# A change to a kernel

A Trainium2 kernel in Tile. Each change is traced through the code before it is run; then its result is given, and at the end why.

## The inputs

From the reference program:

~~~python
D_MODEL = 1024
BATCH = 1
SEQ = 1024
DEPTH = 1
D_MIX = D_MODEL
SC_WIDTH = D_MIX // 4
SC_GROUPS = 4
SC_KERNEL = 3
GDN_WIDTH = D_MIX // 2
GDN_HEADS = 4
GDN_HEAD_DIM = GDN_WIDTH // GDN_HEADS
GDN_CONV = 4
GDN_CHUNK = 64
SB_WIDTH = D_MIX - SC_WIDTH - GDN_WIDTH
SB_HEADS = 4
SB_HEAD_DIM = SB_WIDTH // SB_HEADS
SB_BLOCK = 128
D_FF = 256 * ((8 * D_MODEL // 3 + 255) // 256)
FFN_CONV = 3
NORM_EPS = 1e-6
SPLIT_SIZES = (SC_WIDTH, SC_WIDTH, SC_WIDTH,
               GDN_WIDTH, GDN_WIDTH, GDN_WIDTH, GDN_WIDTH, GDN_HEADS, GDN_HEADS,
               SB_WIDTH, SB_WIDTH, SB_WIDTH)
D_IN_PROJ = 3 * SC_WIDTH + 4 * GDN_WIDTH + 2 * GDN_HEADS + 3 * SB_WIDTH
kernel_name = 'hymba_style_conv_gdn_stickbreaking_hybrid'
_drawn_inputs = setup_inputs
def setup_inputs(seed: int = 0) -> dict:
    key = jax.random.key(seed)
    ks = jax.random.split(key, 16)
    f32 = jnp.float32
    nrm = lambda k, shape: jax.random.normal(k, shape, f32)
    dt = jnp.exp(jax.random.uniform(ks[6], (DEPTH, GDN_HEADS), f32, np.log(1e-3), np.log(1e-1)))
    return {
        'x': nrm(ks[0], (BATCH, SEQ, D_MODEL)),
        'w_norm_mix': 1.0 + 0.02 * nrm(ks[1], (DEPTH, D_MODEL)),
        'w_mix_in': nrm(ks[2], (DEPTH, D_MODEL, D_IN_PROJ)) * D_MODEL ** -0.5,
        'w_sconv': nrm(ks[3], (DEPTH, SC_KERNEL, SC_WIDTH)) * SC_KERNEL ** -0.5,
        'w_gdn_conv': nrm(ks[4], (DEPTH, GDN_CONV, 3 * GDN_WIDTH)) * GDN_CONV ** -0.5,
        'gdn_a_log': jnp.log(jax.random.uniform(ks[5], (DEPTH, GDN_HEADS), f32, 1.0, 16.0)),
        'gdn_dt_bias': dt + jnp.log(-jnp.expm1(-dt)),
        'w_gdn_norm': 1.0 + 0.02 * nrm(ks[7], (DEPTH, GDN_HEAD_DIM)),
        'w_mix_out': nrm(ks[8], (DEPTH, D_MIX, D_MODEL)) * D_MIX ** -0.5,
        'w_norm_ffn': 1.0 + 0.02 * nrm(ks[9], (DEPTH, D_MODEL)),
        'w_ffn_up': nrm(ks[10], (DEPTH, D_MODEL, 2 * D_FF)) * D_MODEL ** -0.5,
        'w_ffn_conv': nrm(ks[11], (DEPTH, FFN_CONV, 2 * D_FF)) * FFN_CONV ** -0.5,
        'w_ffn_down': nrm(ks[12], (DEPTH, D_FF, D_MODEL)) * D_FF ** -0.5,
        'w_norm_final': 1.0 + 0.02 * nrm(ks[13], (D_MODEL,)),
    }
def setup_inputs(seed=0):
    import zlib
    import numpy as np
    out = dict(_drawn_inputs(seed))
    spreads = {}
    factors = {'w_gdn_norm': 7.349, 'w_norm_ffn': 4.347, 'w_norm_final': 2.742}
    for name, (base, spread) in spreads.items():
        noise = np.random.default_rng([zlib.crc32(name.encode()), seed]).standard_normal(out[name].shape)
        drawn = base * np.exp(spread * noise) if base else spread * noise
        out[name] = __import__('jax').numpy.asarray(drawn.astype(out[name].dtype))
    for name, factor in factors.items():
        out[name] = (out[name] * factor).astype(out[name].dtype)
    return out
~~~

## The kernel

This version passes the check below.

~~~python
from contextlib import ExitStack
import concourse.bass as bass
import concourse.tile as tile
from concourse import mybir
from concourse._compat import with_exitstack
from concourse.masks import make_identity
F32 = mybir.dt.float32
F32R = mybir.dt.float32r
AF = mybir.ActivationFunctionType
ALU = mybir.AluOpType
PSUM = bass.MemoryType.PSUM
DRAM = bass.MemoryType.DRAM
P = 128
L = 1024
D = 1024
KT = D // P
NB = L // P
GH = 4
SH = 4
FF = 2816
NF = FF // P
EPS = 1e-6
NEG = -1e30
_OFF = dict(scb=0, scc=256, sch=512, gq=768, gk=1280, gv=1792, gz=2304, gab=2816, sq=2824, sk=3080, sv=3336)
CM = [("sq", 0), ("sk", 0), ("gk", 0), ("gk", 1), ("gk", 2), ("gk", 3), ("gq", 0), ("sq", 1), ("sk", 1),
      ("gq", 1), ("gq", 2), ("gq", 3), ("gv", 0), ("gz", 0), ("gv", 1), ("gv", 2),
      ("gz", 1), ("gv", 3), ("gz", 2), ("gz", 3),
      ("scc", 0), ("sch", 0), ("scc", 1), ("sch", 1), ("scb", 0), ("scb", 1)]
C_WN = 0
C_WG = C_WN + KT
C_SC = C_WG + 1
C_GC = C_SC + 2 * 3
C_FC = C_GC + 12 * 4
C_AL = C_FC + 44 * 3
C_DT = C_AL + 4
C_N = C_DT + 4
X_AT = (1, 3, 4, 5)
R_SB0 = (1.323, 7)
R_GATE = (0.111, 8)
R_SB1 = (1.008, 70)
R_DEC = (0.471, 71)
R_P1 = (0.291, 80)
R_INV = (0.532, 110)
R_REST = (1.728, 155)
R_MO = 1.98
LB = 3
LAG = 3
AHEAD = 8
HP = 10
@with_exitstack
def trunk(ctx: ExitStack, tc: tile.TileContext, xT, x, cst, wcm, wsv, wout, wnf, wup, wdn, wfin, out):
    nc = tc.nc
    sb = ctx.enter_context(tc.tile_pool(name="sb", bufs=1))
    dr = ctx.enter_context(tc.tile_pool(name="dr", bufs=1, space=DRAM))
    BUFS = dict(x8=8, e8=8, at=2, cv=4, s2=9, wr=2, wh=2, wl=2)
    def T(shape, dt, tag, name, bufs=None):
        return sb.tile(shape, dt, tag=tag, name=name, bufs=bufs or BUFS.get(tag, 1))
    def x8(shape, name, dt=F32):
        return T(shape, dt, "x8", name)
    def e8(shape, name, dt=F32):
        return T(shape, dt, "e8", name)
    def cv(name, dt=F32, tag="cv"):
        return T([P, 1024], dt, tag, name)
    def s2(name, dt=F32, shape=(P, 520)):
        return T(list(shape), dt, "s2", name)
    def small(shape, name, bufs=1):
        return T(shape, F32, name, name, bufs=bufs)
    def f32(ap):
        return ap.bitcast(F32)
    def copy(out_, in_, scale=None):
        if scale is None:
            nc.scalar.activation(out_, in_, AF.Copy)
        else:
            nc.scalar.activation(out_, in_, AF.Copy, scale=scale)
    def tt(eng, out_, a, b, op):
        eng.tensor_tensor(out_, a, b, op=op)
    def stt(out_, a, s, b, op0, op1):
        nc.vector.scalar_tensor_tensor(out_, a, s, b, op0=op0, op1=op1)
    mul, add, sub = ALU.mult, ALU.add, ALU.subtract
    ck = small([P, C_N], "ck")
    nc.scalar.dma_start(ck, cst)
    ident = small([P, P], "ident")
    make_identity(nc, ident)
    ones = small([P, P], "ones")
    nc.gpsimd.memset(ones, 1.0)
    negtri = small([P, P], "negtri")
    nc.gpsimd.memset(negtri, -1.0)
    nc.gpsimd.affine_select(negtri, negtri, pattern=[[1, P]], compare_op=ALU.is_ge, fill=0.0, base=0, channel_multiplier=-1)
    maskadd = small([P, P], "maskadd")
    nc.gpsimd.memset(maskadd, 0.0)
    nc.gpsimd.affine_select(maskadd, maskadd, pattern=[[1, P]], compare_op=ALU.is_ge, fill=NEG, base=0, channel_multiplier=-1)
    eps = small([P, 1], "eps")
    nc.gpsimd.memset(eps, EPS)
    kscr = dr.tile([GH, P, L], F32, name="kscr")
    qscr = dr.tile([GH, P, L], F32, name="qscr")
    vscr = dr.tile([GH, P, L], F32, name="vscr")
    zscr = dr.tile([GH, P, L], F32, name="zscr")
    gscr = dr.tile([NB * GH, P], F32, name="gscr")
    yscr = dr.tile([KT, P, L], F32, name="yscr")
    x2scr = dr.tile([NB, P, D], F32, name="x2scr")
    gmid = dr.tile([NF, P, L], F32, name="gmid")
    pp = ctx.enter_context(tc.tile_pool(name="psa", bufs=1, space=PSUM))
    ctx.enter_context(tc.manual_schedule(engines={mybir.EngineType.PE}))
    def mm(name):
        return pp.tile([P, 1024], F32, tag="mm", name=name, bufs=2)
    def ms(name):
        return pp.tile([P, 512], F32, tag="ms", name=name, bufs=4)
    def split_w(raw, shape, name, tags):
        h = T(shape, F32R, tags[0], name + "h")
        l = T(shape, F32R, tags[1], name + "l")
        copy(h, raw)
        tt(nc.gpsimd, l, raw, f32(h), sub)
        return h, l
    def load_w(src, shape, name, tags=("wh", "wl")):
        raw = T(shape, F32, "wr", name)
        nc.sync.dma_start(raw, src)
        return split_w(raw, shape, name, tags)
    xh, xl = [], []
    for i in range(KT // 2):
        xh.append(x8([P, 2, L], f"xh{i}", F32R))
        xl.append(x8([P, 2, L], f"xl{i}", F32R))
    def load_xT(k, parts=1):
        raw = cv(f"xT{k}")
        wn = ck[:, C_WN + k:C_WN + k + 1]
        w = L // parts
        for i in range(parts):
            t = slice(i * w, (i + 1) * w)
            nc.sync.dma_start(raw[:, t], xT[k * P:(k + 1) * P, t])
            h, l = xh[k // 2][:, k % 2, t], xl[k // 2][:, k % 2, t]
            copy(h, raw[:, t], scale=wn)
            stt(l, raw[:, t], wn, f32(h), mul, sub)
    def mm_cm(ps, w_h, w_l, k, first, last):
        for th in range(2):
            nc.tensor.matmul(ps[th], lhsT=w_h, rhs=xh[k // 2][:, k % 2, th * 512:(th + 1) * 512], start=first, stop=False)
        for th in range(2):
            nc.tensor.matmul(ps[th], lhsT=w_h, rhs=xl[k // 2][:, k % 2, th * 512:(th + 1) * 512], start=False, stop=False)
        for th in range(2):
            nc.tensor.matmul(ps[th], lhsT=w_l, rhs=xh[k // 2][:, k % 2, th * 512:(th + 1) * 512], start=False, stop=last)
    ssq = small([P, NB], "ssq")
    def load_x(i):
        xt = e8([P, 2, D], f"xs{i}")
        nc.sync.dma_start(xt, x[2 * i * P:(2 * i + 2) * P, :].rearrange("(a p) d -> p a d", p=P))
        return xt
    def square(i, xt):
        for a in range(2):
            nc.scalar.activation(xt[:, a, :], xt[:, a, :], AF.Square, accum_out=ssq[:, 2 * i + a:2 * i + a + 1])
    rstd = small([P, NB], "rstd")
    rb = T([P, L], F32, "rb", "rb")
    def stats():
        nc.scalar.activation(rstd, ssq, AF.Sqrt, bias=eps, scale=1.0 / D)
        nc.vector.reciprocal(rstd, rstd)
        diag = cv("diag")
        for i in range(NB):
            nc.vector.tensor_scalar(diag[:, i * P:(i + 1) * P], ident, rstd[:, i:i + 1], None, op0=mul)
        for th in range(2):
            pr = ms(f"prb{th}")
            nc.tensor.matmul(pr, lhsT=ones, rhs=diag[:, th * 512:(th + 1) * 512], start=True, stop=True)
            copy(rb[:, th * 512:(th + 1) * 512], pr)
    g1 = [mm("pm0"), mm("pm1")]
    g1b = [ms("pm2a"), ms("pm2b")]
    g1ps = [[g1[0][:, 0:512], g1[0][:, 512:1024]], [g1[1][:, 0:512], g1[1][:, 512:1024]], [g1b[0], g1b[1]]]
    xs = None
    for ks in ((0,), (1,), (2, 3), (4, 5), (6, 7)):
        n = len(ks) * P
        w_h, w_l = load_w(wcm[0:3, :, ks[0] * P:ks[0] * P + n].rearrange("t p k -> p t k"), [P, 3, n], f"wf{ks[0]}", ("at", "at") if ks[-1] == KT - 1 else ("wh", "wl"))
        for kk, k in enumerate(ks):
            load_xT(k, 2 if k == 0 else 1)
            if k == KT - 2:
                square(*xs)
            for t in range(3):
                if k == KT - 1 and t == 1:
                    stats()
                mm_cm(g1ps[t], w_h[:, t, kk * P:(kk + 1) * P], w_l[:, t, kk * P:(kk + 1) * P], k, k == 0, k == KT - 1)
            if k in X_AT:
                if xs is not None:
                    square(*xs)
                xs = (X_AT.index(k), load_x(X_AT.index(k)))
    def scaled(ps, name):
        p = cv(name)
        if len(ps) == 1:
            tt(nc.vector, p, ps[0], rb, mul)
        else:
            for th in range(2):
                s = slice(th * 512, (th + 1) * 512)
                tt(nc.vector, p[:, s], ps[th], rb[:, s], mul)
        return p
    def conv(p, name, w, taps):
        acc = cv(name)
        copy(acc, p, scale=w[:, taps - 1:taps])
        for s in range(1, taps):
            stt(acc[:, s:], p[:, :L - s], w[:, taps - 1 - s:taps - s], acc[:, s:], mul, add)
        return acc
    def silu_to(p, sg, dst):
        nc.scalar.activation(sg, p, AF.Sigmoid)
        tt(nc.gpsimd, p, p, sg, mul)
        nc.sync.dma_start(dst, p)
    qa, ql, kk_ = {}, {}, {}
    scp = {}
    def halves(r):
        return slice(64 * r, 64 * r + 64), slice(64 - 64 * r, 128 - 64 * r)
    def epilogue(kind, j, ps):
        n = f"{kind}{j}"
        if kind == "scb":
            a = scp["conv", j]
            tt(nc.vector, a, ps[0], a, mul)
            nc.sync.dma_start(yscr[j], a)
            return
        finish(kind, j, scaled(ps, "p_" + n))
    def finish(kind, j, p):
        n = f"{kind}{j}"
        if kind in ("gq", "gk", "gv"):
            part = ("gq", "gk", "gv").index(kind)
            c0 = C_GC + (part * 4 + j) * 4
            acc = conv(p, "a_" + n, ck[:, c0:c0 + 4], 4)
            silu_to(acc, p, (qscr, kscr, vscr)[part][j])
        elif kind == "gz":
            sg = cv("s_" + n)
            silu_to(p, sg, zscr[j])
        elif kind == "sq":
            q = qa[j] = e8([P, 2, L], "qa" + n, F32R)
            lo = ql[j] = e8([P, 2, L], "ql" + n, F32R)
            for r in range(2):
                own, oth = halves(r)
                copy(q[own, r, :], p[own])
                copy(q[oth, r, :], p[own])
                tt(nc.gpsimd, lo[own, r, :], p[own], f32(q[own, r, :]), sub)
                copy(lo[oth, r, :], f32(lo[own, r, :]))
        elif kind == "sk":
            a = kk_[j] = e8([P, 2, L], "kk" + n, F32R)
            for r in range(2):
                own, oth = halves(r)
                copy(a[own, r, :], p[own])
                tt(nc.vector, a[oth, r, :], p[own], f32(a[own, r, :]), sub)
        elif kind in ("scc", "sch"):
            scp[kind] = p
            if kind == "sch":
                tt(nc.gpsimd, p, p, scp["scc"], mul)
                c0 = C_SC + j * 3
                a = scp["conv", j] = conv(p, "a_" + n, ck[:, c0:c0 + 3], 3)
                tt(nc.gpsimd, a, a, rb, mul)
    wts = {}
    done = set()
    def get_w(idx):
        if idx not in wts:
            kind, j = CM[idx]
            wts[idx] = load_w(wcm[idx], [P, 1024], f"w{kind}{j}")
        return wts[idx]
    def dense(first, last):
        for idx in range(first, last):
            kind, j = CM[idx]
            w_h, w_l = get_w(idx)
            pt = mm(f"pd{idx}")
            for k in range(KT):
                if k == 1 and idx + 1 < len(CM):
                    get_w(idx + 1)
                mm_cm([pt[:, 0:512], pt[:, 512:1024]], w_h[:, k * P:(k + 1) * P], w_l[:, k * P:(k + 1) * P], k, k == 0, k == KT - 1)
                if k == KT - 1:
                    epilogue(kind, j, [pt])
                    done.add(idx)
                yield
    vst = [e8([P, 4, 512], f"vst{i}", F32R) for i in range(2)]
    gab = small([P, NB, 8], "gab")
    def sv_gab():
        ws = [load_w(wsv[:, 4 * c:4 * c + 4, :], [P, 4, 264], f"wsv{c}") for c in range(2)]
        for i in range(0, NB, 2):
            if i % 4 == 0:
                pvs = [mm(f"psv{i}"), mm(f"psv{i + 1}")]
            half = slice((i % 4 // 2) * 512, (i % 4 // 2) * 512 + 512)
            for a, c in ((0, 0), (1, 0), (0, 1), (1, 1)) if i == NB - 2 else ((0, 0), (0, 1), (1, 0), (1, 1)):
                sv_mm(pvs[a][:, half], ws[c], 4 * c, i + a)
                if c == 1:
                    sv_out(pvs[a][:, half], i + a)
                    if i + a == NB - 1:
                        get_w(3)
                yield
    def sv_mm(pv, w, k0, i):
        t = slice(i * P, (i + 1) * P)
        for k in range(k0, k0 + 4):
            w_h, w_l = w[0][:, k % 4, :], w[1][:, k % 4, :]
            h, l = xh[k // 2][:, k % 2, t], xl[k // 2][:, k % 2, t]
            nc.tensor.matmul(pv[:, 0:264], lhsT=h, rhs=w_h, start=k == 0, stop=False)
            nc.tensor.matmul(pv[:, 0:264], lhsT=h, rhs=w_l, start=False, stop=False)
            nc.tensor.matmul(pv[:, 0:264], lhsT=l, rhs=w_h, start=False, stop=k == KT - 1)
    def sv_out(pv, i):
        r = rstd[:, i:i + 1]
        dst = vst[i // 4][:, i % 4, :].rearrange("p (h two d) -> p h two d", h=SH, two=2)
        src = pv[:, 0:256].rearrange("p (h d) -> p h d", h=SH)
        copy(dst[:, :, 0, :], src, scale=r)
        stt(dst[:, :, 1, :], src, r, f32(dst[:, :, 0, :]), mul, sub)
        copy(gab[:, i, :], pv[:, 256:264], scale=r)
    PIECES = []
    for h in range(SH):
        for tb in range(NB):
            hi = (tb + 1) * P
            while hi > 0:
                lo = max(0, hi - 512)
                PIECES.append((h, tb, lo, hi))
                hi = lo
    sbs = {}
    def sb_a(i):
        h, tb, lo, hi = PIECES[i]
        j, r = h // 2, h % 2
        n, w = (tb + 1) * P, hi - lo
        nm = f"{h}_{tb}_{lo}"
        pz = ms("pz" + nm)
        t = slice(tb * P, (tb + 1) * P)
        nc.tensor.matmul(pz[:, 0:w], lhsT=qa[j][:, r, t], rhs=kk_[j][:, r, lo:hi], start=True, stop=False)
        nc.tensor.matmul(pz[:, 0:w], lhsT=ql[j][:, r, t], rhs=kk_[j][:, r, lo:hi], start=False, stop=True)
        sg, om = s2("sg" + nm), s2("om" + nm)
        nc.scalar.activation(om[:, 0:w], pz[:, 0:w], AF.Sigmoid, scale=-0.125)
        nc.scalar.activation(sg[:, 0:w], pz[:, 0:w], AF.Sigmoid, scale=0.125)
        if hi == n:
            d = slice(w - P, w)
            nc.gpsimd.affine_select(om[:, d], om[:, d], pattern=[[-1, P]], compare_op=ALU.is_gt, fill=1.0, base=0, channel_multiplier=1)
            nc.gpsimd.affine_select(sg[:, d], sg[:, d], pattern=[[-1, P]], compare_op=ALU.is_gt, fill=0.0, base=0, channel_multiplier=1)
            nc.gpsimd.memset(om[:, w:w + 1], 1.0)
            init = 1.0
        else:
            init = sbs[i - 1][1][:, 0:1]
            nc.gpsimd.tensor_copy(om[:, w:w + 1], init)
        nc.vector.tensor_tensor_scan(om[:, 0:w][:, ::-1], om[:, 0:w][:, ::-1], om[:, 0:w][:, ::-1], init, op0=mul, op1=ALU.bypass)
        tt(nc.gpsimd, sg[:, 0:w], sg[:, 0:w], om[:, 1:w + 1], mul)
        sbs[i] = (sg, om)
    def sb_b(i):
        h, tb, lo, hi = PIECES[i]
        nm, w = f"{h}_{tb}_{lo}", hi - lo
        sg = sbs[i][0]
        pa = ms("pa" + nm)
        nb = w // P
        for b in range(nb):
            nc.tensor.transpose(out=pa[:, b * P:(b + 1) * P], in_=sg[:, b * P:(b + 1) * P], identity=ident)
        at = T([P, 4, 2, P], F32R, "at", "at" + nm)
        pav = pa[:, 0:w].rearrange("p (b t) -> p b t", b=nb)
        copy(at[:, 0:nb, 0, :], pav)
        tt(nc.vector, at[:, 0:nb, 1, :], pav, f32(at[:, 0:nb, 0, :]), sub)
        sbs[i] = (at, sbs[i][1])
    def sb_c(i):
        h, tb, lo, hi = PIECES[i]
        j, r = h // 2, h % 2
        own, _ = halves(r)
        n, nb = (tb + 1) * P, (hi - lo) // P
        at = sbs[i][0]
        if hi == n and tb % 2 == 0:
            sbs["po"] = ms(f"po{h}_{tb}")
        po = sbs["po"]
        for b in range(nb):
            s = lo // P + b
            nc.tensor.matmul(po[:, (tb % 2) * 256:(tb % 2) * 256 + 256], lhsT=vst[s // 4][:, s % 4, h * P:(h + 1) * P],
                             rhs=at[:, b, :, :].rearrange("p a t -> p (a t)"),
                             start=hi == n and b == 0, stop=lo == 0 and b == nb - 1)
        if lo == 0 and tb % 2 == 1:
            pv = po.rearrange("p (a two t) -> p a two t", a=2, two=2)
            yb = s2(f"yb{h}_{tb}")[own, 0:256]
            d = yb.rearrange("p (a t) -> p a t", a=2)
            copy(d, pv[0:64, :, 0, :])
            tt(nc.vector, d, pv[0:64, :, 1, :], d, add)
            tt(nc.vector, d, pv[64:128, :, 0, :], d, add)
            tt(nc.vector, d, pv[64:128, :, 1, :], d, add)
            nc.sync.dma_start(yscr[6 + j, own, (tb - 1) * P:(tb + 1) * P], yb)
    def sb_attention(j):
        per = len(PIECES) // 2
        first, last = j * per, (j + 1) * per
        for i in range(first, last + LB + 1):
            if i < last:
                sb_a(i)
            yield
            if first <= i - LB < last:
                sb_b(i - LB)
            yield
            if first <= i - LB - 1 < last:
                sb_c(i - LB - 1)
            yield
    Gc = small([P, NB, GH], "Gc")
    beta = small([P, NB, GH], "beta")
    nke = small([P, NB, GH], "nke")
    br2 = small([P, NB, GH], "br2")
    snk = small([P, NB, GH], "snk")
    egn = small([P, NB, GH], "egn")
    def gdn_gates():
        x1 = small([P, NB, GH], "gx1")
        tt(nc.vector, x1, gab[:, :, 0:4], ck[:, C_DT:C_DT + 4].unsqueeze(1).broadcast_to([P, NB, GH]), add)
        e = small([P, NB, GH], "ge")
        nc.vector.tensor_scalar(e, x1, -1.0, None, op0=mul)
        tt(nc.vector, e, e, x1, ALU.min)
        nc.scalar.activation(e, e, AF.Exp)
        al = small([P, GH], "gal")
        nc.scalar.activation(al, ck[:, C_AL:C_AL + 4], AF.Exp)
        z = small([P, NB, GH], "gz_")
        nc.vector.tensor_scalar(z, e, 2.0, None, op0=add)
        nc.vector.reciprocal(z, z)
        tt(nc.vector, z, z, e, mul)
        z2 = small([P, NB, GH], "gz2")
        tt(nc.vector, z2, z, z, mul)
        pl = small([P, NB, GH], "gpl")
        nc.vector.tensor_scalar(pl, z2, 1.0 / 17, 1.0 / 15, op0=mul, op1=add)
        for c in (13, 11, 9, 7, 5, 3, 1):
            tt(nc.vector, pl, pl, z2, mul)
            nc.vector.tensor_scalar(pl, pl, 1.0 / c, None, op0=add)
        tt(nc.vector, pl, pl, z, mul)
        nc.vector.tensor_scalar(pl, pl, 2.0, None, op0=mul)
        stt(x1, x1, 0.0, pl, ALU.max, add)
        tt(nc.vector, x1, x1, al.unsqueeze(1).broadcast_to([P, NB, GH]), mul)
        nc.scalar.activation(beta, gab[:, :, 4:8], AF.Sigmoid)
        yield
        pg = ms("pG")
        nc.tensor.matmul(pg[:, 0:32], lhsT=negtri, rhs=x1.rearrange("p n h -> p (n h)"), start=True, stop=True)
        copy(Gc.rearrange("p n h -> p (n h)"), pg[:, 0:32])
        yield
        pt = ms("pGt")
        nc.tensor.transpose(out=pt[0:32, 0:P], in_=Gc.rearrange("p n h -> p (n h)"), identity=ident)
        gt = T([32, P], F32, "t64", "gt")
        copy(gt, pt[0:32, 0:P])
        nc.sync.dma_start(gscr, gt)
        yield
    U, Lc, LL, DD = [], [], [], []
    def load_blk(dst, scr, n):
        nc.sync.dma_start(dst, scr[:, :, n * P:(n + 1) * P].rearrange("h p c -> p h c"))
    def v4(t):
        return t[:, 0:512].rearrange("p (h c) -> p h c", h=GH)
    def load_gf(dst, n, m):
        nc.sync.dma_start(dst, gscr[n * GH:(n + m) * GH, :].rearrange("(o h) c -> o (h c)", o=1).broadcast_to([P, m * GH * P]))
    def decay(g, n):
        for h in range(GH):
            stt(g[:, h, :], g[:, h, :], Gc[:, n, h:h + 1], maskadd, sub, ALU.min)
    def bc(ap, m=P):
        return ap.unsqueeze(2).broadcast_to([P, GH, m])
    def decays():
        for n in range(0, NB, 4):
            ut = e8([P, 4, GH, P], f"U{n}")
            U.append(ut)
            load_gf(ut.rearrange("p m h c -> p (m h c)"), n, 4)
            yield
            for m in range(4):
                decay(ut[:, m], n + m)
                yield
            nc.scalar.activation(ut, ut, AF.Exp)
            yield
    def prep1():
        kbs = {}
        def load_k(n):
            kbs[n] = v4(s2(f"kb{n}"))
            load_blk(kbs[n], kscr, n)
        for n in range(NB):
            if n == 0:
                LL.append(e8([P, 2, 1024], "LL"))
                Lc.append(LL[0][:, 0, :].rearrange("p (c u) -> p c u", u=32))
            if n == 0:
                load_k(0)
                yield
            if n + 1 < NB:
                load_k(n + 1)
            kb = kbs[n]
            pg = ms(f"pg{n}")
            for h in range(GH):
                nc.tensor.matmul(pg[:, h * P:(h + 1) * P], lhsT=kb[:, h, :], rhs=kb[:, h, :], start=True, stop=True)
            jk = small([P, P], "jk1")
            for h in range(GH):
                nc.vector.scalar_tensor_tensor(jk, pg[:, h * P:(h + 1) * P], 1.0, ident, op0=mul, op1=mul, accum_out=nke[:, n, h:h + 1])
            nc.vector.tensor_scalar(nke[:, n, :], nke[:, n, :], EPS, None, op0=add)
            rc = small([P, GH], "rc", bufs=2)
            nc.vector.reciprocal(rc, nke[:, n, :])
            tt(nc.vector, br2[:, n, :], rc, beta[:, n, :], mul)
            u = U[n // 4][:, n % 4]
            for h in range(GH):
                stt(u[:, h, :], pg[:, h * P:(h + 1) * P], br2[:, n, h:h + 1], u[:, h, :], mul, mul)
            for q in range(4):
                s = slice(32 * q, 32 * q + 32)
                nc.gpsimd.tensor_copy(Lc[0][s, :, n * GH:(n + 1) * GH].rearrange("p c u -> p u c"), u[s, :, s])
            yield
    def inverse():
        Lf, Xf = LL[0][:, 1, :], cv("Xinv")
        nc.vector.transpose(Lf, LL[0][:, 0, :])
        Lm = Lf.rearrange("p (i k) -> p i k", i=32)
        X = Xf.rearrange("p (i j) -> p i j", i=32)
        nc.gpsimd.memset(Xf, 0.0)
        nc.gpsimd.memset(Xf[:, 0:1024:33], 1.0)
        tmp = s2("iv")
        for k in range(31):
            a, b = 31 - k, k + 1
            t = tmp[:, 0:a * b].rearrange("p (i j) -> p i j", i=a)
            tt(nc.vector, t, Lm[:, k + 1:, k:k + 1].broadcast_to([P, a, b]), X[:, k:k + 1, 0:b].broadcast_to([P, a, b]), mul)
            tt(nc.vector, X[:, k + 1:, 0:b], X[:, k + 1:, 0:b], t, sub)
            if k % 2 == 1:
                yield
        Dc, Dtc = (LL[0][:, i, :].rearrange("p (a b) -> p a b", b=32) for i in range(2))
        DD.extend((Dc, Dtc))
        nc.vector.transpose(Dc.rearrange("p a b -> p (a b)"), X.rearrange("p i j -> p j i"))
        nc.vector.transpose(Dtc.rearrange("p a b -> p (a b)"), Xf)
        yield
    st = {n: {} for n in range(NB)}
    H0, H1 = slice(0, 64), slice(64, 128)
    QB = [(slice(64 * p, 64 * p + 32), slice(64 * p + 32, 64 * p + 64)) for p in range(2)]
    def prep2(n):
        us = slice(n * GH, (n + 1) * GH)
        Dc, Dtc = DD
        u = U[n // 4][:, n % 4]
        Tt = st[n]["Tt"] = v4(cv(f"Tt{n}", tag="at"))
        nc.gpsimd.memset(Tt, 0.0)
        t64 = T([64, GH, 64], F32, "t64", f"t64{n}")
        nc.gpsimd.memset(t64, 0.0)
        dn = T([P, GH, 32], F32, "dn", f"dn{n}")
        nc.gpsimd.tensor_copy(dn, Dc[:, :, us].rearrange("p j u -> p u j"))
        for q in range(4):
            s = slice(32 * q, 32 * q + 32)
            nc.gpsimd.tensor_copy(Tt[s, :, s], Dtc[s, :, us].rearrange("p i u -> p u i"))
            if q < 2:
                nc.gpsimd.tensor_copy(t64[s, :, s], dn[s, :, :])
        yield
        pw = ms(f"pw{n}")
        for a, b in QB:
            for h in range(GH):
                nc.tensor.matmul(pw[b, h * 32:(h + 1) * 32], lhsT=u[a, h, b], rhs=dn[a, h, :], start=True, stop=True)
        w1 = T([P, GH, 32], F32, "w1", f"w1{n}")
        for a, b in QB:
            copy(w1[b], pw[b, 0:128].rearrange("p (h c) -> p h c", h=GH))
        yield
        py = ms(f"py{n}")
        for a, b in QB:
            for h in range(GH):
                nc.tensor.matmul(py[a, h * 32:(h + 1) * 32], lhsT=w1[b, h, :], rhs=Tt[b, h, b], start=True, stop=True)
        b = QB[0][1]
        for h in range(GH):
            nc.tensor.matmul(py[b, h * 32:(h + 1) * 32], lhsT=Tt[b, h, b], rhs=w1[b, h, :], start=True, stop=True)
        pyv = py[:, 0:128].rearrange("p (h c) -> p h c", h=GH)
        copy(t64[b, :, 0:32], pyv[b], scale=-1.0)
        for a, b in QB:
            copy(Tt[a, :, b], pyv[a], scale=-1.0)
        yield
        pw2 = ms(f"pw2{n}")
        for h in range(GH):
            nc.tensor.matmul(pw2[H1, h * 64:(h + 1) * 64], lhsT=u[H0, h, H1], rhs=t64[:, h, :], start=True, stop=True)
        w2 = T([P, GH, 64], F32, "w2", f"w2{n}")
        copy(w2[H1], pw2[H1, 0:256].rearrange("p (h c) -> p h c", h=GH))
        yield
        py2 = ms(f"py2{n}")
        for h in range(GH):
            nc.tensor.matmul(py2[H0, h * 64:(h + 1) * 64], lhsT=w2[H1, h, :], rhs=Tt[H1, h, H1], start=True, stop=True)
        copy(Tt[H0, :, H1], py2[H0, 0:256].rearrange("p (h c) -> p h c", h=GH), scale=-1.0)
        yield
    def prep3(n):
        s = st[n]
        ld = e8([P, 4, GH, P], f"ld{n}")
        kb, qb, vb, zb = (ld[:, i] for i in range(4))
        for dst, scr in ((kb, kscr), (qb, qscr), (vb, vscr), (zb, zscr)):
            load_blk(dst, scr, n)
        m2 = e8([P, 4, GH, P], f"m2{n}")
        at, dec, eg, kd = (m2[:, i] for i in range(4))
        load_gf(dec.rearrange("p h c -> p (h c)"), n, 1)
        nc.scalar.activation(eg, dec, AF.Exp)
        egl = small([P, GH], "egl", bufs=2)
        nc.gpsimd.tensor_copy(egl, eg[:, :, P - 1])
        kds = small([P, GH], "kds", bufs=2)
        tt(nc.vector, kds, dec[:, :, P - 1], Gc[:, n, :], sub)
        nc.scalar.activation(kds, kds, AF.Exp)
        tt(nc.vector, kds, kds, br2[:, n, :], mul)
        decay(dec, n)
        nc.scalar.activation(dec, dec, AF.Exp)
        yield
        pkq = ms(f"pkq{n}")
        for h in range(GH):
            nc.tensor.matmul(pkq[:, h * P:(h + 1) * P], lhsT=kb[:, h, :], rhs=qb[:, h, :], start=True, stop=True)
        for h in range(GH):
            stt(at[:, h, :], pkq[:, h * P:(h + 1) * P], br2[:, n, h:h + 1], dec[:, h, :], mul, mul)
        yield
        pk = ms(f"pk{n}")
        for h in range(GH):
            nc.tensor.transpose(out=pk[:, h * P:(h + 1) * P], in_=kb[:, h, :], identity=ident)
        tt(nc.vector, kd, v4(pk), bc(kds), mul)
        pv = ms(f"pv{n}")
        for h in range(GH):
            nc.tensor.transpose(out=pv[:, h * P:(h + 1) * P], in_=vb[:, h, :], identity=ident)
        tt(nc.vector, vb, v4(pv), bc(snk[:, n, :]), mul)
        yield
        pq = ms(f"pq{n}")
        for h in range(GH):
            nc.tensor.transpose(out=pq[:, h * P:(h + 1) * P], in_=qb[:, h, :], identity=ident)
        nc.scalar.activation(dec, v4(pq), AF.Square)
        tt(nc.gpsimd, qb, qb, eg, mul)
        nq = small([P, GH], "nq", bufs=2)
        nc.vector.tensor_reduce(nq, dec, axis=mybir.AxisListType.X, op=add)
        nc.vector.tensor_scalar(nq, nq, P * EPS, P * EPS * EPS, op0=mul, op1=add)
        s.update(kb=kb, qe=qb, kd=kd, vs=vb, at=at, egl=egl, nq=nq, zb=zb, jk=dec)
        yield
    S = {}
    def chain(n):
        s = st[n]
        if n > 0:
            p1 = ms(f"p1{n}")
            for h in range(GH):
                nc.tensor.matmul(p1[:, h * P:(h + 1) * P], lhsT=s["kb"][:, h, :], rhs=S[n][:, h, :], start=True, stop=True)
            r = v4(s2(f"r{n}"))
            for h in range(GH):
                stt(r[:, h, :], p1[:, h * P:(h + 1) * P], egn[:, n, h:h + 1], s["vs"][:, h, :], mul, add)
            yield
        else:
            r = s["vs"]
        p2 = ms(f"p2{n}")
        for h in range(GH):
            nc.tensor.matmul(p2[:, h * P:(h + 1) * P], lhsT=s["Tt"][:, h, :], rhs=r[:, h, :], start=True, stop=True)
        vn = v4(s2(f"vn{n}"))
        copy(vn, v4(p2))
        if 0 < n < NB - 1:
            sx = v4(s2(f"sx{n}"))
            tt(nc.gpsimd, sx, S[n], bc(s["egl"]), mul)
        yield
        if n < NB - 1:
            p4 = ms(f"p4{n}")
            for h in range(GH):
                nc.tensor.matmul(p4[:, h * P:(h + 1) * P], lhsT=s["kd"][:, h, :], rhs=vn[:, h, :], start=True, stop=True)
            S[n + 1] = v4(s2(f"S{n + 1}"))
            if n > 0:
                tt(nc.vector, S[n + 1], sx, v4(p4), add)
            else:
                copy(S[n + 1], v4(p4))
        po = ms(f"pco{n}")
        for h in range(GH):
            o = po[:, h * P:(h + 1) * P]
            if n > 0:
                nc.tensor.matmul(o, lhsT=s["qe"][:, h, :], rhs=S[n][:, h, :], start=h == 0, stop=False)
                nc.tensor.matmul(o, lhsT=s["at"][:, h, :], rhs=vn[:, h, :], start=False, stop=h == GH - 1)
            else:
                nc.tensor.matmul(o, lhsT=s["at"][:, h, :], rhs=vn[:, h, :], start=True, stop=True)
        nc.scalar.activation(s["jk"], v4(po), AF.Square)
        f = small([P, GH], "fo", bufs=2)
        nc.vector.tensor_reduce(f, s["jk"], axis=mybir.AxisListType.X, op=add)
        stt(f, f, 1.0 / P, s["nq"], mul, add)
        nc.scalar.activation(f, f, AF.Ln)
        nc.scalar.activation(f, f, AF.Exp, scale=-0.5)
        on = s["on"] = v4(s2(f"on{n}"))
        tt(nc.vector, on, v4(po), bc(f), mul)
        yield
    def post(n):
        s = st[n]
        pt = ms(f"pyt{n}")
        for h in range(GH):
            nc.tensor.transpose(out=pt[:, h * P:(h + 1) * P], in_=s["on"][:, h, :], identity=ident)
        y = v4(s2(f"yg{n}"))
        stt(y, v4(pt), ck[:, C_WG:C_WG + 1], s["zb"], mul, mul)
        done.add(("post", n))
        nc.sync.dma_start(yscr[2:6, :, n * P:(n + 1) * P].rearrange("h p c -> p h c"), y)
    def adv(gen, steps=1):
        for _ in range(steps):
            with tc.high_priority(offset=HP):
                if next(gen, "end") == "end":
                    return False
        return True
    def weave(main, *others):
        credit = [0.0] * len(others)
        for step, _ in enumerate(main):
            for i, (g, rate, first) in enumerate(others):
                credit[i] += rate if step >= first else 0
                while credit[i] >= 1:
                    credit[i] -= 1
                    adv(g)
    def chained(*gens):
        for g in gens:
            yield from g
    def after(ready, gen):
        while not ready():
            yield
        yield from gen
    def mark(what):
        done.add(what)
        yield
    def set_log_exp():
        tc.keep_in_program_order(nc.scalar.preload_act_table_set("natural_log_exp_and_others"))
    def gdn_rest():
        while 19 not in done:
            yield
        set_log_exp()
        nc.scalar.activation(snk, nke, AF.Ln)
        nc.scalar.activation(snk, snk, AF.Exp, scale=0.5)
        nc.scalar.activation(egn, Gc, AF.Exp)
        nc.vector.tensor_scalar(egn, egn, -1.0, None, op0=mul)
        yield from prep3(0)
        for n in range(NB):
            c = chain(n)
            nxt = chained(prep2(n + 1), prep3(n + 1)) if n + 1 < NB else iter(())
            alive = True
            while alive:
                alive = adv(c)
                yield
                adv(nxt)
                yield
                adv(nxt)
                yield
            if n > 0:
                post(n - 1)
            yield
            while adv(nxt):
                yield
        yield
        yield
        post(NB - 1)
        yield
    wo = {}
    def load_wo(k):
        t = x8([P, 2, D], f"wo{k}", F32R)
        h, l = t[:, 0, :], t[:, 1, :]
        raw = T([P, D], F32, "wr", f"wor{k}")
        nc.sync.dma_start(raw, wout[k * P:(k + 1) * P, :])
        copy(h, raw)
        tt(nc.gpsimd if k % 2 else nc.vector, l, raw, f32(h), sub)
        wo[k] = (h, l)
    def last_pair():
        idx = (len(CM) - 2, len(CM) - 1)
        pts = [mm(f"pd{i}") for i in idx]
        for k in range(KT):
            for i, pt in zip(idx, pts):
                w_h, w_l = get_w(i)
                mm_cm([pt[:, 0:512], pt[:, 512:1024]], w_h[:, k * P:(k + 1) * P], w_l[:, k * P:(k + 1) * P], k, k == 0, k == KT - 1)
                yield
            if k % 2 == 1 and k < KT - 1:
                load_wo(k - 1)
                load_wo(k)
        for i, pt in zip(idx, pts):
            epilogue(*CM[i], [pt])
        load_wo(KT - 2)
        load_wo(KT - 1)
    early = [(CM[t], scaled([g1[t]] if t < 2 else g1ps[2], f"p_{CM[t][0]}{CM[t][1]}")) for t in range(3)]
    def finish_early():
        for (kind, j), p in early:
            finish(kind, j, p)
            yield
    sb0, sb1 = sb_attention(0), sb_attention(1)
    rest = after(lambda: "t0" in done, gdn_rest())
    weave(chained(sv_gab(), dense(3, len(CM) - 2), last_pair()),
          (finish_early(), 0.5, 1),
          (sb0, *R_SB0),
          (gdn_gates(), *R_GATE),
          (sb1, *R_SB1),
          (decays(), *R_DEC),
          (chained(prep1(), mark("p1")), *R_P1),
          (after(lambda: "p1" in done, chained(inverse(), prep2(0), mark("t0"))), *R_INV),
          (rest, *R_REST))
    wnb = T([P, D], F32, "rb", "wnb")
    nc.sync.dma_start(wnb, wnf.broadcast_to([P, D]))
    mo = {}
    def mo_load(n):
        while ("post", n) not in done:
            assert adv(rest)
        yr = cv(f"yr{n}").rearrange("p (k t) -> p k t", k=KT)
        yl = yr.bitcast(F32R)
        xr = cv(f"xr{n}")
        yh = [s2(f"yh{n}{a}", F32R)[:, 0:512].rearrange("p (k t) -> p k t", k=4) for a in range(2)]
        for lo, hi in ((2, 8), (0, 2)) if n == 0 else ((0, 8),):
            nc.sync.dma_start(yr[:, lo:hi, :], yscr[lo:hi, :, n * P:(n + 1) * P].rearrange("k p t -> p k t"))
            for a in range(2):
                b, e = max(lo, 4 * a), min(hi, 4 * a + 4)
                if b < e:
                    h = yh[a][:, b - 4 * a:e - 4 * a, :]
                    copy(h, yr[:, b:e, :])
                    tt(nc.vector, yl[:, b:e, :], yr[:, b:e, :], f32(h), sub)
        nc.sync.dma_start(xr, x[n * P:(n + 1) * P, :])
        mo[n] = (xr, yh, yl, mm(f"pmo{n}"))
    def mo_mm(n, ks):
        xr, yh, yl, po = mo[n]
        for k in ks:
            h, l = yh[k // 4][:, k % 4, :], yl[:, k, :]
            wh_, wl_ = wo[k]
            first, last = k == (2 if n == 0 else 0), k == (1 if n == 0 else KT - 1)
            for c in range(2):
                nc.tensor.matmul(po[:, c * 512:(c + 1) * 512], lhsT=h, rhs=wh_[:, c * 512:(c + 1) * 512], start=first, stop=False)
            for c in range(2):
                nc.tensor.matmul(po[:, c * 512:(c + 1) * 512], lhsT=h, rhs=wl_[:, c * 512:(c + 1) * 512], start=False, stop=False)
            for c in range(2):
                nc.tensor.matmul(po[:, c * 512:(c + 1) * 512], lhsT=l, rhs=wh_[:, c * 512:(c + 1) * 512], start=False, stop=last)
            yield
    HALF = D // 2
    FAC = {}
    H2_TAG = ("wr", "wr", "wh", "wh", "wl", "wl", "at", "at")
    def mo_ep(n):
        xr, _, _, po = mo[n]
        tt(nc.vector, xr, xr, po, add)
        h2 = cv(f"h2{n}", tag=H2_TAG[n])
        q2 = small([P, 1], "q2", bufs=2)
        nc.scalar.activation(h2, xr, AF.Square, accum_out=q2)
        nc.scalar.activation(q2, q2, AF.Sqrt, bias=eps, scale=1.0 / D)
        nc.vector.reciprocal(q2, q2)
        stt(h2, xr, q2, wnb, mul, mul)
        nc.sync.dma_start(x2scr[n], xr)
        mo[n] = h2
    def factor(what, n, src, tile_of):
        if what not in FAC:
            FAC[what] = [tile_of([P, 4, HALF], f"f{what}{a}", F32R) for a in "hl"]
        ph = ms(f"ph{what}{n}")
        for k in range(4):
            nc.tensor.transpose(out=ph[:, k * P:(k + 1) * P], in_=src[:, k * P:(k + 1) * P], identity=ident)
        t = slice(n * P, (n + 1) * P)
        dh, dl = (f[:, :, t] for f in FAC[what])
        phv = ph.rearrange("p (k t) -> p k t", k=4)
        copy(dh, phv)
        tt(nc.vector, dl, phv, f32(dh), sub)
    LO, HI = slice(0, HALF), slice(HALF, D)
    def mo_tr(n):
        h2 = mo[n]
        if n < NB // 2:
            factor("B11", n, h2[:, LO], e8)
            factor("B21", n, h2[:, HI], e8)
            return
        m = n - NB // 2
        h1 = mo[m]
        tt(nc.gpsimd, h1[:, LO], h2[:, LO], h1[:, LO], sub)
        factor("T1", m, h1[:, LO], e8)
        factor("B22", m, h2[:, HI], e8)
        tt(nc.gpsimd, h2[:, LO], h2[:, HI], h2[:, LO], sub)
        tt(nc.gpsimd, h2[:, HI], h2[:, HI], h1[:, LO], sub)
        tt(nc.gpsimd, h1[:, HI], h1[:, HI], h2[:, HI], sub)
    def mo_late(what, last=None):
        for m in range(NB // 2 - 1) if last is None else (last,):
            h1, h2 = mo[m], mo[m + NB // 2]
            factor(what, m, {"T2": h2[:, HI], "T3": h2[:, LO], "T4": h1[:, HI]}[what], x8)
    raws, ops, acc_of = {}, {}, {}
    OP_TAGS = ("s2",) * 4 + ("wh", "wl", "wr") * 2
    n_ops = [0]
    def op_tile(name):
        tag = OP_TAGS[n_ops[0] % len(OP_TAGS)]
        n_ops[0] += 1
        if tag == "s2":
            return [s2(name + a, F32R)[:, 0:HALF] for a in "hl"]
        t = T([P, 2, HALF], F32R, tag, name)
        return [t[:, 0, :], t[:, 1, :]]
    up_tiles = {}
    def up_load(i):
        if i < NF and i not in raws:
            if i == 0:
                raws[i] = [cv(f"wu{i}{a}") for a in range(2)]
            else:
                if not up_tiles:
                    up_tiles["raw"] = x8([P, 2, D], "wu")
                    up_tiles["sum"] = x8([P, 4, HALF], "ws")
                raws[i] = [up_tiles["raw"][:, a, :] for a in range(2)]
            for a in range(2):
                nc.sync.dma_start(raws[i][a], wup[2 * i + a])
    sums = {}
    def up_sum(i, what):
        if i == 0:
            if not sums:
                t = T([P, 2, HALF], F32, "rb", "ws0")
                sums.update({(0, "S1"): t[:, 0, :], (0, "S2"): t[:, 1, :], (0, "S4"): t[:, 0, :], (0, "S3"): t[:, 1, :]})
            return sums[0, what]
        return up_tiles["sum"][:, ("S1", "S2", "S4", "S3").index(what), :]
    def up_op(i, what):
        up_load(i)
        g, v = raws[i]
        a11, a12, a21, a22 = g[:, LO], g[:, HI], v[:, LO], v[:, HI]
        h, l = op_tile(f"{what}_{i}")
        src = {"A11": a11, "A12": a12, "A22": a22}.get(what)
        if src is None:
            src = up_sum(i, what)
            if what == "S1":
                tt(nc.gpsimd, src, a21, a22, add)
            elif what == "S2":
                tt(nc.vector, src, up_sum(i, "S1"), a11, sub)
            elif what == "S4":
                tt(nc.vector, src, a12, up_sum(i, "S2"), sub)
            else:
                tt(nc.gpsimd, src, a11, a21, sub)
        copy(h, src)
        tt(nc.vector if what != "A22" else nc.gpsimd, l, src, f32(h), sub)
        ops[i, what] = h, l
    def product(o, i, what, fac, first):
        h, l = ops.pop((i, what))
        bh, bl = FAC[fac]
        for k in range(4):
            wk = slice(k * P, (k + 1) * P)
            for j, (w, b) in enumerate(((h, bh), (h, bl), (l, bh))):
                nc.tensor.matmul(o, lhsT=w[:, wk], rhs=b[:, k, :], start=first and k + j == 0, stop=k == 3 and j == 2,
                                 skip_group_check=not first)
    class Pair:
        def __init__(self, i):
            self.i = i
            self.x = mm(f"pu{i}")[:, 0:HALF]
            self.u, self.v = (cv(f"u{a}{i}", tag="at" if i % 2 else "cv") for a in "gv")
        def p1(self):
            product(self.x, self.i, "A11", "B11", True)
            copy(self.u[:, LO], self.x)
        def p2(self):
            y = ms(f"py{self.i}")
            product(y, self.i, "A12", "B21", True)
            tt(nc.vector, self.u[:, LO], y, self.u[:, LO], add)
        def p5(self):
            self.z = ms(f"pz{self.i}")
            product(self.z, self.i, "S1", "T1", True)
            copy(self.v[:, HI], self.z)
        def p6(self):
            product(self.x, self.i, "S2", "T2", False)
            copy(self.u[:, HI], self.x)
        def p3(self):
            product(self.z, self.i, "S4", "B22", False)
            tt(nc.vector, self.u[:, HI], self.z, self.u[:, HI], add)
        def p7(self):
            product(self.x, self.i, "S3", "T3", False)
            tt(nc.vector, self.v[:, HI], self.x, self.v[:, HI], add)
        def p4(self):
            product(self.x, self.i, "A22", "T4", False)
            copy(self.v[:, LO], self.x)
        def conv(self, half):
            src = (self.u, self.v)[half]
            t = 2 * self.i + half
            acc = cv(f"ua{t}")
            w = ck[:, C_FC + t * 3:C_FC + t * 3 + 3]
            copy(acc, src, scale=w[:, 2:3])
            stt(acc[:, 1:], src[:, :L - 1], w[:, 1:2], acc[:, 1:], mul, add)
            stt(acc[:, 2:], src[:, :L - 2], w[:, 0:1], acc[:, 2:], mul, add)
            if half == 0:
                nc.scalar.activation(acc, acc, AF.Silu)
                self.g = acc
            else:
                tt(nc.vector, acc, self.g, acc, mul)
                nc.sync.dma_start(gmid[self.i], acc)
    def out_proj():
        mo_load(0)
        for n in range(NB):
            if n + 1 < NB:
                mo_load(n + 1)
            yield from mo_mm(n, (2, 3, 4, 5, 6, 7, 0, 1) if n == 0 else range(KT))
            mo_ep(n)
            if n > 0:
                mo_tr(n - 1)
    weave(out_proj(), (rest, R_MO, 0))
    SEQ = [(i, w) for i in range(NF) for w in (("A11", "A12", "S1", "S2", "S4", "S3") if i == 0 else ("A11", "S1", "S2", "A12", "S4", "S3")) + ("A22",)]
    used, made = [0], [0]
    def ahead(n=1, far=AHEAD):
        used[0] += n
        while made[0] < min(len(SEQ), used[0] + far):
            up_op(*SEQ[made[0]])
            made[0] += 1
    ahead(0, 4)
    prev = Pair(0)
    prev.p1()
    mo_late("T2")
    prev.p2()
    mo_tr(NB - 1)
    mo_late("T2", NB // 2 - 1)
    mo_late("T3")
    mo_late("T3", NB // 2 - 1)
    mo_late("T4")
    mo_late("T4", NB // 2 - 1)
    ahead(2)
    prev.p5()
    ahead()
    prev.p6()
    ahead()
    prev.p3()
    ahead()
    prev.p7()
    ahead()
    for i in range(1, NF):
        pr = Pair(i)
        pr.p1()
        ahead()
        pr.p5()
        ahead()
        prev.p4()
        ahead()
        prev.conv(0)
        pr.p6()
        ahead()
        prev.conv(1)
        pr.p2()
        ahead()
        pr.p3()
        ahead()
        pr.p7()
        ahead()
        prev = pr
    prev.p4()
    prev.conv(0)
    prev.conv(1)
    wfb = T([P, D], F32, "rb", "wfb")
    nc.sync.dma_start(wfb, wfin.broadcast_to([P, D]))
    q3 = small([P, 2, NB], "q3")
    NG = NF // 2
    def down_load(c, g):
        cs = slice(c * 512, (c + 1) * 512)
        w = load_w(wdn[2 * g * P:(2 * g + 2) * P, cs].rearrange("(f p) e -> p f e", p=P), [P, 2, 512], f"wd{c}_{g}")
        gr = x8([P, 2, L], f"gr{c}_{g}")
        nc.sync.dma_start(gr, gmid[2 * g:2 * g + 2].rearrange("f p t -> p f t"))
        gh, gl = e8([P, 2, L], f"gh{c}_{g}", F32R), e8([P, 2, L], f"gl{c}_{g}", F32R)
        for f in range(2):
            copy(gh[:, f, :], gr[:, f, :])
            tt(nc.vector, gl[:, f, :], gr[:, f, :], f32(gh[:, f, :]), sub)
        return w + (gh, gl)
    def down_mm(o, g, t, ops):
        w_h, w_l, gh, gl = ops
        tk = slice(t * P, (t + 1) * P)
        for f in range(2):
            nc.tensor.matmul(o, lhsT=gh[:, f, tk], rhs=w_h[:, f, :], start=g == 0 and f == 0, stop=False)
            nc.tensor.matmul(o, lhsT=gh[:, f, tk], rhs=w_l[:, f, :], start=False, stop=False)
            nc.tensor.matmul(o, lhsT=gl[:, f, tk], rhs=w_h[:, f, :], start=False, stop=g == NG - 1 and f == 1)
    def x2_load(c):
        for i in range(2):
            x3.append(e8([P, 4, 512], f"x3_{2 * c + i}"))
            nc.sync.dma_start(x3[2 * c + i], x2scr[4 * i:4 * i + 4, :, c * 512:(c + 1) * 512].rearrange("t p d -> p t d"))
    def down_out(c, t, o):
        d = x3[2 * c + t // 4][:, t % 4, :]
        tt(nc.vector, d, o, d, add)
        jk = cv(f"y{c}_{t}")[:, 0:512]
        nc.scalar.activation(jk, d, AF.Square, accum_out=q3[:, c, t:t + 1])
        if c == 0:
            tt(nc.gpsimd, d, d, wfb[:, 0:512], mul)
        else:
            r = small([P, 1], "r3", bufs=4)
            tt(nc.vector, r, q3[:, 0, t:t + 1], q3[:, 1, t:t + 1], add)
            nc.scalar.activation(r, r, AF.Sqrt, bias=eps, scale=1.0 / D)
            nc.vector.reciprocal(r, r)
            e = x3[t // 4][:, t % 4, :]
            copy(e, e, scale=r)
            stt(d, d, r, wfb[:, 512:], mul, mul)
            nc.sync.dma_start(out[t * P:(t + 1) * P, 0:512], e)
            nc.sync.dma_start(out[t * P:(t + 1) * P, 512:], d)
    x3 = []
    def down(c):
        acc = [ms(f"pdm{c}_{t}") for t in range(4)]
        def group(g, t, ops):
            if t == 4 and len(acc) == 4:
                big = [mm(f"pdn{c}_{i}") for i in range(2)]
                acc.extend(big[i % 2][:, (i // 2) * 512:(i // 2 + 1) * 512] for i in range(4))
            down_mm(acc[t], g, t, ops)
        mm_first = (4, 5, 6, 7, 0, 1, 2, 3)
        for g in range(NG - 2):
            ops = down_ops.pop((c, g), None) or down_load(c, g)
            for t in mm_first if c else range(NB):
                group(g, t, ops)
        ops = [down_load(c, g) for g in (NG - 2, NG - 1)]
        for t in range(NB + LAG):
            if t < NB:
                group(NG - 2, mm_first[t], ops[0])
            if t >= LAG:
                u = mm_first[t - LAG]
                group(NG - 1, u, ops[1])
                down_out(c, u, acc[u])
    down_ops = {}
    x2_load(0)
    x2_load(1)
    down(0)
    down(1)
def kernel(x, w_norm_mix, w_mix_in, w_sconv, w_gdn_conv, gdn_a_log, gdn_dt_bias, w_gdn_norm,
           w_mix_out, w_norm_ffn, w_ffn_up, w_ffn_conv, w_ffn_down, w_norm_final):
    import numpy as np
    import concourse.bacc as bacc
    from concourse.bass_utils import run_bass_kernel_spmd
    f = lambda a: np.asarray(a)
    con = np.ascontiguousarray
    xm = con(f(x)[0])
    wi = f(w_mix_in)[0]
    def pack(w, cols):
        return con(np.stack([w[:, c:c + P].reshape(KT, P, P).transpose(1, 0, 2).reshape(P, KT * P) for c in cols]))
    sv = np.concatenate([wi[:, _OFF["sv"]:_OFF["sv"] + 256], wi[:, _OFF["gab"]:_OFF["gab"] + 8]], axis=1)
    rep = lambda a: np.repeat(f(a)[0][None, :], P, axis=0)
    up_cols = [c for i in range(NF) for c in (i * P, FF + i * P)]
    fc = f(w_ffn_conv)[0]
    cst = np.concatenate([
        f(w_norm_mix)[0].reshape(KT, P).T,
        f(w_gdn_norm)[0][:, None],
        f(w_sconv)[0].reshape(3, 2, P).transpose(2, 1, 0).reshape(P, 6),
        f(w_gdn_conv)[0].reshape(4, 12, P).transpose(2, 1, 0).reshape(P, 48),
        np.stack([fc[:, c:c + P].T for c in up_cols], axis=1).reshape(P, 44 * 3),
        rep(gdn_a_log), rep(gdn_dt_bias)], axis=1)
    arrays = dict(
        xT=con(xm.T), x=xm, cst=con(cst),
        wcm=pack(wi, [_OFF[k] + j * P for k, j in CM]),
        wsv=con(sv.reshape(KT, P, 264).transpose(1, 0, 2)),
        wout=con(f(w_mix_out)[0]), wnf=con(f(w_norm_ffn)), wup=pack(f(w_ffn_up)[0], up_cols),
        wdn=con(f(w_ffn_down)[0]), wfin=con(f(w_norm_final)[None, :]))
    nc = bacc.Bacc("TRN2", target_bir_lowering=False, num_devices=1)
    aps = {n: nc.dram_tensor(n + "_in", a.shape, F32, kind="ExternalInput").ap() for n, a in arrays.items()}
    out = nc.dram_tensor("out_dram", (L, D), F32, kind="ExternalOutput").ap()
    with tile.TileContext(nc) as tc:
        trunk(tc, *(aps[n] for n in ("xT", "x", "cst", "wcm", "wsv", "wout", "wnf", "wup", "wdn", "wfin")), out)
    r = run_bass_kernel_spmd(nc, [{n + "_in": a for n, a in arrays.items()}], core_ids=[0])
    return r.results[0]["out_dram"].reshape(1, L, D)
~~~

## The check

Each version is built for the chip and then run in the instruction-level simulator with its race detector on. The run must end, and the outputs must be finite and agree with the reference within bounds. A version can fail by a data race, a semaphore race, a deadlock, NaN or inf, wrong values, a read of memory that it has not written, or a refusal by the build. The simulator fills memory that was never written with NaN and refuses most reads of bytes that still belong to an earlier tile. Tile gives a tile its slot at its first write; tiles of one tag take their slots in the order in which the code first writes them, while other ready work may be reordered; a deadlock over slots is found when the kernel is built. The race detector takes semaphore waits and drains, with what follows from them, as order. Queue order serves between TensorE's matmuls and transposes, except in the row-tile case below; on another engine it does not order a compute instruction's write after an earlier compute instruction's read, whatever the distance. It also counts as data races, when nothing orders them, two engines on one PSUM bank and 32-partition quadrant, reads included; two matmuls from different row tiles of one tiling mode into one bank and quadrant; and two Pool instructions in which different Q7 cores both read or both write the same 16 partitions, the cores being counted from each operand's start partition. A wait on an engine's compute instruction covers its earlier compute instructions. Most reads of SBUF or PSUM bytes last written under another tensor's name are refused, padding included.

## Change 1, to the kernel above

~~~diff
--- before.py
+++ after.py
@@ -34,6 +34,7 @@
 C_AL = C_FC + 44 * 3
 C_DT = C_AL + 4
 C_N = C_DT + 4
+QL_AT = {("gk", 0): 0, ("sk", 1): 1}
 X_AT = (1, 3, 4, 5)
 R_SB0 = (1.323, 7)
 R_GATE = (0.111, 8)
@@ -208,6 +209,11 @@
         finish(kind, j, scaled(ps, "p_" + n))
     def finish(kind, j, p):
         n = f"{kind}{j}"
+        if (kind, j) in QL_AT:
+            lo = ql[QL_AT[kind, j]]
+            for r in range(2):
+                own, oth = halves(r)
+                copy(lo[oth, r, :], f32(lo[own, r, :]))
         if kind in ("gq", "gk", "gv"):
             part = ("gq", "gk", "gv").index(kind)
             c0 = C_GC + (part * 4 + j) * 4
@@ -224,7 +230,6 @@
                 copy(q[own, r, :], p[own])
                 copy(q[oth, r, :], p[own])
                 tt(nc.gpsimd, lo[own, r, :], p[own], f32(q[own, r, :]), sub)
-                copy(lo[oth, r, :], f32(lo[own, r, :]))
         elif kind == "sk":
             a = kk_[j] = e8([P, 2, L], "kk" + n, F32R)
             for r in range(2):
~~~

### Trace

1. The diff, hunk by hunk.
- Hunk 1 adds `QL_AT = {("gk", 0): 0, ("sk", 1): 1}`, a map from a `finish` call to an index of `ql`.
- Hunk 2, at the top of `finish`, emits `copy(lo[oth, r, :], f32(lo[own, r, :]))` for r = 0, 1 on ScalarE. It touches the `e8` tile `ql[0]` in `finish("gk", 0)` and `ql[1]` in `finish("sk", 1)`.
- Hunk 3 removes that copy from the `sq` branch. No tile, tag, shape or PSUM bank is added.

2. Does `ql[...]` exist when looked up? `CM` begins sq0, sk0, gk0, and `finish_early` runs them in that order, so `ql[0]` is set two calls before gk0. In `dense`, sq1 is index 7 and sk1 is index 8, so `ql[1]` is set one epilogue earlier. Neither lookup raises.

3. Who writes the source? `tt(nc.gpsimd, lo[own, r, :], p[own], f32(q[own, r, :]), sub)` stays in the `sq` branch for both r, under the same tile, traced before the moved copy. Tile draws the read-after-write edge from GpSimd to ScalarE. The operands are those of the removed line: r = 0 reads partitions 0–63 and writes 64–127, r = 1 the reverse, SBUF on both sides. The tile's first write is still the GpSimd subtraction, so `e8` slot order is unaltered.

4. Who reads the `oth` half? In `sb_a`: `lhsT=ql[j][:, r, t]`, all 128 partitions. Dependencies come from trace order, so the copy has to be traced before the first `sb_a` of that j. This needs the `weave` arithmetic.

5. Case j = 0. `finish_early` has rate 0.5 from step 1. Credit is 0.5 at step 1, 1.0 at step 2 (sq0), then sk0 at step 4 and gk0 at step 6. `R_SB0 = (1.323, 7)` gives the first advance of `sb0` at step 7, which is `sb_a(0)`. The copy at step 6 precedes it by one step, so `ql[0]` is complete.

6. Case j = 1, the step count of the main generator. `sv_gab` yields 4 times for each i in 0, 2, 4, 6: steps 0–15. `dense(3, ...)` yields 8 times per index, so index idx occupies steps 16 + 8(idx − 3) to 23 + 8(idx − 3). The epilogue runs at `k == KT - 1`, before that step's `yield`.
- idx 3 (gk1): steps 16–23.
- idx 7 (sq1): steps 48–55, epilogue before the yield of step 55.
- idx 8 (sk1): steps 56–63, epilogue before the yield of step 63.
`R_SB1 = (1.008, 70)` makes the first advance of `sb1` at step 70. Is its first piece j = 1? Pieces per head: tb 0–3 give one each, tb 4–7 two each, 12 in all; `per` = 24, and piece 24 has h = 2, j = 1. The copy at step 63 is seven steps ahead. `sb_a` also needs `kk_[1]`, made in the very call that now holds the copy.

7. Can the delay let a slot be reused under the copy? `ql[j]` is released only after all accessors, and the `sb_a` matmuls are later accessors than the copy. Its lifetime therefore ends where it did. The copy does not read `p`, so no `cv` tile is held longer by a new reader.

8. ScalarE neighbours, and a possible cycle. In gk0 the two copies come before `conv`'s `copy(acc, p, scale=...)`, after sk0's `copy(a[own, r, :], p[own])`. They wait on the GpSimd subtractions of sq0, which wait on `q` copies traced earlier and on an `e8` slot that they needed before as well. In sk1 they come before `copy(a[own, r, :], p[own])`, the first write of `kk_[1]`, and allocate nothing. Every new edge points from an earlier traced instruction to a later one. TensorE is under `manual_schedule`; the first `ql[0]` matmul (step 7) waits on copies from step 6 that depend on no matmul traced later, so no loop closes.

9. Waits lost with the removed line. It made ScalarE wait on GpSimd's write of `lo[own]` inside the `sq` branch. Later writers of the `cv` slot of `p_sq` are held by that tile's release, which depends on the GpSimd read itself. The matmul on `ql` has its own edges to both writers. The two moved copies touch different r columns, so they do not overlap each other.

10. Weighing. The values written are identical and only their position moves. The riskiest access is `lhsT=ql[0][:, r, t]` in `sb_a(0)`, which would meet unwritten partitions if traced first; the start step 7 in `R_SB0 = (1.323, 7)` against gk0's finish at step 6 closes it. What remains is a small chance that altered scheduling upsets slot allocation at build. The version is expected to pass.

Verdict before the run: it passes the check (chance of passing: 92 in 100).

### Result

The version passed the check. It also gave the right result on a Trainium2 chip.

## Why change 1 passed

A near version read memory that it had not written, or went out of bounds:

~~~text
RuntimeError: Attempt to read data for sbuf tensor qlsq1_1473 (id: 174) accessed memory that's potentially conflicting with
  - xs2_252 (line 58, id: 42)
~~~

From that version to this one:

~~~diff
--- before.py
+++ after.py
@@ -35,5 +35,5 @@
 C_DT = C_AL + 4
 C_N = C_DT + 4
-QL_AT = {("gk", 0): 0, ("gq", 1): 1}
+QL_AT = {("gk", 0): 0, ("sk", 1): 1}
 X_AT = (1, 3, 4, 5)
 R_SB0 = (1.323, 7)
~~~

The weak point is `lhsT=ql[j][:, r, t]` in `sb_a`, which reads all 128 partitions, while the `sq` branch now writes only `lo[own, r, :]`. Tile takes dependencies from trace order, so the moved copy must be traced before the first `sb_a` of that j. The code's `weave` counts decide this; the message supplies the refusal of bytes still under another tile's name.

For j = 0 the copy comes at step 6 and `R_SB0 = (1.323, 7)` starts at 7. For j = 1, `sv_gab` takes steps 0–15 and `dense` eight per index from 3. `("sk", 1)` is index 8, steps 56–63, so its copy precedes `R_SB1 = (1.008, 70)`.

The near version used `("gq", 1)`, index 9, steps 64–71, with the copy in step 71. `sb_a(24)` (h = 2, r = 0) was traced at step 70, when partitions 64–127 of `ql[1][:, 0, :]` were unwritten. The message names `qlsq1_1473` against `xs2_252`, also an `e8` tile, which held those bytes earlier; it names no instruction, so the `ql` matmul of `sb_a(24)` is the likely reader. That matmul stands in the passing kernel too, protected by the copy inside the `sq` branch at step 55. The near version on a chip: not run.

The trace in hindsight. The forecast was right. Steps 5 and 6 decided it, by placing each moved copy in the `weave` step count: 6 against 7, and 63 against 70. Step 10 ranked j = 0 as riskiest for its one-step margin; the near version broke the same condition at j = 1, where moving one `CM` index later puts the copy at 71. Step 8's ScalarE neighbours are trace order only, and its no-cycle argument rested partly on scheduling under `manual_schedule`, whose code is not printed. The successful build settles step 10's doubt about slot allocation, and the chip run gave the right result.

To carry over. When a write that fills part of a tile is deferred in a kernel traced through interleaved generators, count the main-loop step at which it is traced and compare it with the first step of every generator that reads the whole tile, for each index separately.
